# A change to a kernel

A Trainium2 kernel in raw Bass. Each change is traced through the code before it is run; then its result is given, and at the end why.

## The inputs

From the reference program:

~~~python
D_MODEL = 1024
BATCH = 1
SEQ = 256
DEPTH = 1
MIX_WIDTH = D_MODEL
RWKV_WIDTH = MIX_WIDTH // 2
POOL_WIDTH = MIX_WIDTH - RWKV_WIDTH
HEAD_SIZE = 64
N_HEADS = RWKV_WIDTH // HEAD_SIZE
D_DECAY_LORA = max(32, int(round(1.8 * RWKV_WIDTH ** 0.5 / 32)) * 32)
D_AAA_LORA = max(32, int(round(1.8 * RWKV_WIDTH ** 0.5 / 32)) * 32)
D_GATE_LORA = max(32, int(round(0.6 * RWKV_WIDTH ** 0.8 / 32)) * 32)
POOL_WINDOWS = (2, 4, 8, 16)
N_POOL_GROUPS = len(POOL_WINDOWS)
POOL_GROUP = POOL_WIDTH // N_POOL_GROUPS
D_FF = 256 * ((8 * D_MODEL // 3 + 255) // 256)
SPLIT_SIZES = (RWKV_WIDTH, RWKV_WIDTH, RWKV_WIDTH, D_DECAY_LORA, D_AAA_LORA, D_GATE_LORA, POOL_WIDTH)
RWKV_COLS = sum(SPLIT_SIZES[:6])
IN_COLS = sum(SPLIT_SIZES)
RMS_EPS = 1e-6
GN_EPS = 64e-5
L2_EPS = 1e-12
MIX_WIDTH_2 = D_MODEL
HEAD_DIM = 64
SWA_Q_HEADS = 8
SWA_KV_HEADS = 2
SWA_GROUP = SWA_Q_HEADS // SWA_KV_HEADS
WINDOW = 128
BLOCK = 128
DIFF_HEADS = 4
DIFF_VDIM = 2 * HEAD_DIM
Q_BLOCK = 128
def setup_inputs(seed=0):
    out = dict(first_inputs(seed))
    for name, value in second_inputs(seed + 1).items():
        if name != "x":
            out[name + "_2"] = value
    return out
def setup_inputs(seed=0):
    import zlib
    import numpy as np
    out = dict(_drawn_inputs(seed))
    spreads = {}
    factors = {'w_lora_up': 5.965,
     'a0': 3.165,
     'ln_b': 2.758,
     'g_mix_2': 3.094,
     'sinks_2': 8.0,
     'g_diff_2': 5.406,
     'g_cross_2': 8.0,
     'g_mem_2': 8.0,
     'g_mlp_2': 9.703,
     'g_final_2': 7.953}
    for name, (base, spread) in spreads.items():
        noise = np.random.default_rng([zlib.crc32(name.encode()), seed]).standard_normal(out[name].shape)
        drawn = base * np.exp(spread * noise) if base else spread * noise
        out[name] = __import__('jax').numpy.asarray(drawn.astype(out[name].dtype))
    for name, factor in factors.items():
        out[name] = (out[name] * factor).astype(out[name].dtype)
    return out
~~~

## The kernel

This version passes the check below. Parts that the changes do not touch are left out, as marked.

~~~python
import math
from contextlib import ExitStack
import numpy as np
import concourse.bass as bass
from concourse import mybir
F32 = mybir.dt.float32
F32R = mybir.dt.float32r
I32 = mybir.dt.int32
ALU = mybir.AluOpType
ACT = mybir.ActivationFunctionType
AX_X = mybir.AxisListType.X
P = 128
# ... lines 13 to 36 left out
LEAD = 4
# ... lines 38 to 42 left out
B_CKV = B_FFN2 + 3 * FC
N_CKV = 2 * KC
B_WIN2 = B_CKV + N_CKV
N_WIN2 = 18
B_WOUT2 = B_WIN2 + N_WIN2
# ... lines 48 to 103 left out
def build(nc, t, out):
    ctx = ExitStack()
    with ctx:
# ... lines 107 to 201 left out
        QKV = ar(0, N_WIN2, T)
# ... lines 203 to 273 left out
        c_low, c_sum, ct_mm, ct_ev = \
            sems("c_low c_sum ct_mm ct_ev")
# ... lines 276 to 306 left out
        VALUE_BANKS = [6 + i % 2 for i in range(N_CKV - 1)] + [6]
# ... lines 308 to 325 left out
        def _(sp):
# ... lines 327 to 379 left out
            for i in range(N_CKV):
                load(B_CKV + i, 0, cols("w_ckv_2", i * P))
            for i, k in enumerate(COLS2):
                load(B_WIN2 + i, 0, cols("w_in_2", k * P))
# ... lines 384 to 406 left out
        def _(pe):
# ... lines 408 to 830 left out
            def attention():
                def turn_value(i):
                    pe.wait_ge(c_sum, i + 1)
                    k = i - KC
                    if k >= 2:
                        pe.wait_ge(ct_ev, k if i == N_CKV - 1 else k - 1)
# ... lines 837 to 840 left out
                for i in range(N_CKV):
                    if i == 2:
                        pe.wait_ge(x_upd, 4 * 3)
                    if i == N_CKV - 1:
                        pe.wait_ge(c_sum, i - 1)
                        norm_t("mix2")
                    elif i >= 4:
                        pe.wait_ge(c_sum, i - 3)
# ... lines 849 to 859 left out
                def scores(p):
# ... lines 861 to 864 left out
                    elif p == 4:
                        pe.wait_ge(q_sum, N_WIN2)
# ... lines 867 to 918 left out
                for i in range(N_WIN2):
                    if i >= 3:
                        pe.wait_ge(q_sum, i - 2)
                    if i == 0:
                        pe.wait_ge(ct_ev, KC - 2)
                        first_units(B_WIN2, PS[U_BANKS[0]], PS[U_BANKS[1]], "mix2", 1, True)
                    elif i == 1:
                        turn_memory(N_CKV - 1)
                    else:
                        if i == 3:
                            pe.wait_ge(ct_ev, KC)
                        a_unit_summed(B_WIN2 + i, PS[U_BANKS[i]])
# ... lines 931 to 956 left out
                turn_value(N_WIN2 - 1, 4, 7)
# ... lines 958 to 965 left out
                    last.then_inc(odt_mm, 1)
                scores(5)
                pe.wait_ge(sc_sum, 8)
                for n in range(NT):
                    pe.wait_ge(yt_ready, N_MIXED + (4 if n else 1))
                    b_half(B_WOUT2, 0, XT[:, OUT2_ROWS[0], :], n, start=True)
                turn(3)
                turn(4)
                output(1)
                turn(5)
                turn(6)
                output(2)
                turn(7)
                turn(8)
                for n in (1, 0):
                    pe.wait_ge(pt_ev, 7 if n else 9)
                    for h in range(8):
                        o = PS[6 + n][:, 64 * h:64 * h + 64]
                        kv = slice(64 * (h // 4), 64 * (h // 4) + 64)
                        if n:
                            j, m = 2 * (h % 2) + h // 4, (h // 2) % 2
                            mm(o, pt(j, m, 0), VT2[:, 0, kv], stop=False)
                            last = mm(o, pt(j, m, 1), VT2[:, 1, kv], start=False)
                        else:
                            last = mm(o, pt(4 + h % 2, h // 2, 0), VT2[:, 0, kv])
                    last.then_inc(pv_mm, 1)
                b_half(B_WOUT2 + 3, 0, XT[:, OUT2_ROWS[3], :], 0)
                pe.wait_ge(os_norm, 3)
                pe.wait_ge(pt_ev, 9)
                for b in range(2):
                    for c in (2 * b, 2 * b + 1):
                        for n in range(NT):
                            last = pe.transpose(PS[4 + b][:, (c % 2) * T + n * P:(c % 2) * T + (n + 1) * P],
                                                OSN[:, n, c * P:(c + 1) * P], ident)
                    last.then_inc(odt_mm, 1)
                b_half(B_WOUT2 + 3, 0, XT[:, OUT2_ROWS[3], :], 1)
                for i in range(4, KC):
                    output(i)
            def cross():
                norm_t("cross")
                def scores(h):
                    pe.wait_ge(c_sum, N_CKV + 2 * h + 2)
                    for n in range(NT):
                        for k in range(2):
                            last = mm(PS[h][:, n * T:(n + 1) * T], CQ[:, 2 * h + k, n * P:(n + 1) * P],
                                      CK[:, 2 * h + k, :], start=(k == 0), stop=(k == 1))
                    last.then_inc(sc_mm, 1)
                def turn(h):
                    pe.wait_ge(cp_ready, h + 1)
                    pe.wait_ge(pt_ev, 9 + h)
                    for kb in range(2):
                        for n in range(NT):
                            last = pe.transpose(PS[7][:, kb * T + n * P:kb * T + (n + 1) * P],
                                                CSC[:, h, n * T + kb * P:n * T + (kb + 1) * P], ident)
                    last.then_inc(pt_mm, 1)
                def heads_out(h):
                    pe.wait_ge(pt_ev, 9 + h + 1)
                    if h == 3:
                        pe.wait_ge(yt_ready, N_MIXED + KC + 2)
                    for d in range(2):
                        for kb in range(2):
                            last = mm(PS[4 + h % 3][:, d * T:(d + 1) * T],
                                      CVT[:, kb, h * 2 * P + d * P:h * 2 * P + (d + 1) * P],
                                      CPT[:, h, kb * T:(kb + 1) * T], start=(kb == 0), stop=(kb == 1))
                    last.then_inc(pv_mm, 1)
                def output(c):
                    pe.wait_ge(yt_ready, N_MIXED + KC + c + 1)
                    if c < KC - 1:
                        b_unit(B_CO + c, 0, XT[:, c, :], start=(c == 0))
                    else:
                        b_last(B_CO + c, XT[:, c, :])
                for i in range(KC):
                    if i >= 3:
                        pe.wait_ge(c_sum, N_CKV + i - 2)
                    if i == 0:
                        first_units(B_CQ, PS[C_BANKS[0]], PS[C_BANKS[1]], "cross", 0)
                        pe.wait_ge(x_upd, 4 * 5)
                    elif i > 1:
                        a_unit(B_CQ + i, 0, PS[C_BANKS[i % 3]])
                    if i in (2, 4, 6):
# ... lines 1046 to 1053 stand in the diff
                turn(3)
                pe.wait_ge(sc_exp, 12 + 4)
                output(0)
                heads_out(3)
                for c in range(1, KC):
                    output(c)
            def mlp():
                def up(j, n, dn=0, dj=0, after=None):
                    if j >= 3:
                        pe.wait_ge(r_ready, j - 2 + dj)
                    a_unit(B_MLP + n, dn, PS[4 + j % 3], after)
                def down(j, n, dn=0, dj=0, **k):
                    pe.wait_ge(r_ready, j + 1 + dj)
                    b_unit(B_MLP + n, dn, H[:, j % 3, :], **k)
                up(0, 0, after="mlp")
                up(1, 1)
                down(0, 2, start=True)
                up(2, 3)
                down(1, 4)
                up(3, 5)
                down(2, 6)
                with pe.Fori(0, 9) as i:
                    for k in range(3):
                        up(4 + k, 7 + 2 * k, i * 6, i * 3)
                        down(3 + k, 8 + 2 * k, i * 6, i * 3)
                up(31, 61)
                down(30, 62)
                pe.wait_ge(r_ready, FC2)
                b_last(B_MLP + 63, H[:, 31 % 3, :])
            pe.wait_ge(warm_set, 2)
            warm_up(4)
            pe.wait_ge(const_in, 16)
            pe.wait_ge(first_in, 16)
            pe.transpose(PS[7][:, 0:KC], FIRST, ident[0:KC, 0:KC]).then_inc(vec_tp, 1)
            warm_up(5)
            pe.wait_ge(vec_ready, 1)
            norm_t("ffn1")
            warm_up(8)
            ffn(B_FFN1, 0)
            pe.wait_ge(vec_ready, 2)
            norm_t("mix")
            pe.wait_ge(x_upd, 4 * 1)
            mix()
            norm_t("ffn2")
            pe.wait_ge(x_upd, 4 * 2)
            ffn(B_FFN2, 1)
            attention()
            cross()
            norm_t("mlp")
            pe.wait_ge(x_upd, 4 * 6)
            mlp()
        @block.scalar
        def _(act):
            def split_hi(n, i=None):
                if RAW <= n < 2 * RAW:
                    act.wait_ge(rawx_full[n - RAW], 16)
                else:
                    c = 16 * (n // RAW + (n < RAW))
                    act.wait_ge(raw_full[n % RAW], c if i is None else i * (16 * RING // RAW) + c)
                if n >= RING:
                    act.wait_ge(unit_used, n - RING + 1 if i is None else i * RING + (n - RING + 1))
                act.activation(whi[:, n % RING, :], raw_of(n), ACT.Copy).then_inc(hi_ready, 1)
            splits = Count()
            def split_to(n):
                while splits.n < min(n, N_UNITS):
                    split_hi(splits.n)
                    splits.next()
            def norm_sums(q, src, upd, tiles=range(NT)):
                if q and 0 in tiles:
                    act.activation(SMALL[:, 346 + q:347 + q], con("eps"), ACT.Sqrt)
                for tt in tiles:
                    if upd:
                        act.wait_ge(x_upd, 4 * (upd - 1) + 2 * tt + 2)
                    if q == 0:
                        act.wait_ge(x_in[tt], 16)
                    if q + tt:
                        act.wait_ge(ss, 2 * q + tt)
                    act.activation(SQJ, src[:, tt, :], ACT.Square, accum_out=SS[:, tt:tt + 1]).then_inc(ss, 1)
                    act.wait_ge(ss, 2 * q + tt + 1)
                    act.activation(MS[:, tt:tt + 1], SS[:, tt:tt + 1], ACT.Sqrt, scale=1.0 / D,
# ... lines 1134 to 1146 left out
            def ffn(b, f):
# ... lines 1148 to 1191 left out
                split_to(b + LEAD)
# ... lines 1193 to 1203 left out
                if f:
                    split_to(B_CKV + LEAD)
                    norm_hi("mem", "g_mem_2")
                    norm_sums(3, MEMX, 0)
            def low(i, n, bank, dst, sem_low, sem_sum, base=0):
                split_to(n + LEAD + 1)
# ... lines 1210 to 1213 left out
            def mix():
# ... lines 1215 to 1237 left out
                for i in range(N_WIN):
                    split_to(min(B_WIN + i + LEAD + 1, B_WOUT + RAW))
# ... lines 1240 to 1343 left out
                pooling(1)
                sixth(1)
                rest_of(0)
                across(1)
                split_to(B_WOUT + RING)
                def outward(c):
                    act.wait_ge(s_y_mm, c + 1)
                    act.activation(YO[:, :, c * P:(c + 1) * P], four(PS[7][:, :]), ACT.Copy).then_inc(s_y_ev, 1)
                def deviation(c):
                    act.wait_ge(var_mm, c + 1)
                    act.activation(GVR[0:8, c, :], PS[6 - 2 * c][0:8, 0:P], ACT.Sqrt, scale=1.0 / 64,
                                   bias=con("eps_group", 8)).then_inc(gn_std, 1)
                def upper(c):
                    act.wait_ge(y_val, c + 1)
                    act.activation(XT[:, 0:4, c * P:(c + 1) * P], YO[:, :, c * P:(c + 1) * P], ACT.Copy).then_inc(y_hi, 1)
                for c in range(NT):
                    if c:
                        rest_of(c)
                    act.wait_ge(s_u_mm, c + 1)
                    act.activation(RU[c][:, 1, :], PS[5][:, :], ACT.Copy).then_inc(s_u_ev, 1)
                    if c:
                        split_to(B_WOUT + RING + 1)
                        deviation(0)
                    outward(c)
                upper(0)
                split_to(B_WOUT + RING + 2)
                deviation(1)
                upper(1)
                for c in range(2, LEAD + 1 + KC - RING - 1):
                    split_to(B_WOUT + RING + c + 1)
            def attention():
                row_scale(RRB_MEM, PS[6], RRB_N["mem"])
                for i in range(N_CKV):
                    if i == N_CKV - 1:
                        split_to(B_CKV + i + LEAD + 1)
                        value(i - 2)
                        act.wait_ge(unit_used, B_CKV + N_CKV)
                        norm_hi("mix2", "g_mix_2")
                    low(i, B_CKV + i, PS[Q_BANKS[i % 4]], CLOW, c_low, c_sum)
                    if i == 1:
                        norm_sums(4, X, 3)
                    if i == 4:
                        norm_sums(5, X, 4)
                    if i == 8:
                        row_scale(RRB_ATT, PS[6], RRB_N["mix2"])
                    if KC <= i - 2 < N_CKV - 3:
                        value(i - 2)
                value(N_CKV - 2)
                def exponents(k):
                    j = ORDER[k]
                    kind, n, maps = JOBS[j]
                    act.wait_ge(sc_max, k + 1)
                    nk = (n + 1) * P
                    for m in range(len(maps)):
                        e = SC[:, j, m * nk:(m + 1) * nk]
                        q = 4 * j + m
                        done = m == len(maps) - 1 and kind == "diff"
                        ins = act.activation(e, e, ACT.Exp, bias=NMX[:, q:q + 1], accum_out=SUM[:, q:q + 1])
                        if done:
                            ins.then_inc(sc_exp, 1)
                    if kind == "swa":
                        q = slice(4 * j, 4 * j + len(maps))
                        act.activation(ESK[:, q], ESK[:, q], ACT.Exp).then_inc(sc_exp, 1)
                def turned(k):
                    act.wait_ge(pt_mm, k + 1)
                    act.activation(PTS[:, GROUPS[k], :], PS[TURN_BANKS[k]][:, :], ACT.Copy).then_inc(pt_ev, 1)
                def value_turned(i, n, bank):
                    at = 0 if COLS2[i] == 5 else COLS2[i] - 13
                    act.wait_ge(vt_mm, n + 1)
                    for tt in range(NT):
                        ins = act.activation(VT2[:, tt, at * P:(at + 1) * P], PS[bank][:, tt * P:(tt + 1) * P], ACT.Copy,
                                             scale=RR[:, tt:tt + 1])
                    ins.then_inc(vt_ev, 1)
                def squares(n):
                    act.wait_ge(pv_mm, 2 - n)
                    for h in range(4):
                        ins = act.activation(ODJ[:, (4 * n + h) * P:(4 * n + h + 1) * P], PS[2 + n][:, h * P:(h + 1) * P],
                                             ACT.Square, accum_out=ODS[:, 4 * n + h:4 * n + h + 1])
                    ins.then_inc(od_ss, 1)
                for i in range(N_WIN2):
# ... lines 1424 to 1430 stand in the diff
                    if i in ROPED:
                        r = ROPED.index(i)
                        act.wait_ge(unit_used, B_WIN2 + i + 1)
                        if r >= 2:
                            act.wait_ge(rope_sin, r - 1)
                        for a, b in ((0, 1), (1, 0), (2, 3), (3, 2)):
                            ins = act.activation(SWP[QUADRANTS[a], r % 2, :], PS[U_BANKS[i]][QUADRANTS[b], 0:T], ACT.Copy)
                        ins.then_inc(q_copy, 1)
                    if i == 1:
                        act.wait_ge(lam_arg, 1)
                        act.activation(LEXP, LDOT, ACT.Exp).then_inc(lam_exp, 1)
                    if i == 13:
                        act.wait_ge(rope_done, 9)
                        act.activation(KSW[TOP, :], QKV[BOTTOM, 4, :], ACT.Copy)
                        act.activation(KSW[BOTTOM, :], QKV[TOP, 4, :], ACT.Copy).then_inc(ksw_ready, 1)
                    if i - 2 in VALUES:
                        value_turned(i - 2, VALUES.index(i - 2), 3)
                    if i in EXP_AT:
                        exponents(EXP_AT[i])
# ... lines 1450 to 1456 stand in the diff
                act.activation(ODS, ODS, ACT.Sqrt, scale=1.0 / P, bias=con("eps_block")).then_inc(od_std, 1)
                value_turned(N_WIN2 - 1, 4, 7)
                act.activation(SMALL[:, 359:360], con("eps"), ACT.Exp)
                for h in range(4):
                    act.wait_ge(odt_mm, h // 2 + 1)
                    ins = act.activation(XT[:, 4 + h, 0:T], PS[2 + h // 2][:, (h % 2) * T:(h % 2 + 1) * T], ACT.Copy,
                        scale=GD8)
# ... lines 1464 to 1470 stand in the diff
                exponents(11)
                for k in range(5, 9):
                    turned(k)
                split_to(B_WOUT2 + RING)
                for c in range(4):
                    act.wait_ge(odt_mm, 2 + c // 2 + 1)
                    ins = act.activation(XT[:, c, 0:T], PS[4 + c // 2][:, (c % 2) * T:(c % 2 + 1) * T], ACT.Copy)
                    if c % 2:
                        ins.then_inc(o_hi, 1)
                for c in range(KC - 1):
                    split_to(B_WOUT2 + c + LEAD + 1)
            def value(i):
                k = i - KC
                act.wait_ge(ct_mm, k + 1)
                for tt in range(NT):
                    ins = act.activation(CVT[:, tt, k * P:(k + 1) * P], PS[VALUE_BANKS[i]][:, tt * P:(tt + 1) * P], ACT.Copy,
                                         scale=RMEM[:, tt:tt + 1])
                ins.then_inc(ct_ev, 1)
            def cross():
                def exponents(h):
                    act.wait_ge(sc_max, 12 + h + 1)
                    for n in range(NT):
                        q = 2 * h + n
                        ins = act.activation(CSC[:, h, n * T:(n + 1) * T], PS[h][:, n * T:(n + 1) * T], ACT.Exp,
                                             scale=RQ16[:, n:n + 1], bias=CNM[:, q:q + 1], accum_out=CSUM[:, q:q + 1])
                    ins.then_inc(sc_exp, 1)
                def turned(h):
                    act.wait_ge(pt_mm, 9 + h + 1)
                    act.activation(CPT[:, h, :], PS[7][:, :], ACT.Copy).then_inc(pt_ev, 1)
                def heads_hi(h):
                    act.wait_ge(pv_mm, 4 + h + 1)
                    for d in range(2):
                        ins = act.activation(XT[:, 2 * h + d, 0:T], PS[4 + h % 3][:, d * T:(d + 1) * T], ACT.Copy)
                    ins.then_inc(o_hi, 1)
                norm_hi("cross", "g_cross_2")
                split_to(B_CQ + LEAD)
                for i in range(KC):
                    low(i, B_CQ + i, PS[C_BANKS[i % 3]], CLOW, c_low, c_sum, N_CKV)
                    if i == 1:
                        norm_sums(6, X, 5, [0])
                    if i == 2:
                        norm_sums(6, X, 5, [1])
                    if i in (3, 5, 7):
                        exponents((i - 3) // 2)
                    if i in (5, 7):
                        turned((i - 5) // 2)
                exponents(3)
                turned(2)
                heads_hi(0)
                heads_hi(1)
                turned(3)
                heads_hi(2)
                split_to(B_CO + RING)
                heads_hi(3)
                for c in range(KC - 1):
                    split_to(B_CO + c + LEAD + 1)
            def mlp():
                def chunk(j, i=None):
                    dj, dn = (0, 0) if i is None else (i * 3, i * 6)
                    q = j % 3
                    def next_split(k):
                        n = B_MLP + 2 * j + LEAD + k
                        if n < N_UNITS:
                            split_hi(n, i)
                    act.wait_ge(unit_used, B_MLP + max(0, 2 * j - 1) + 1 + dn)
                    if j >= 3:
                        act.wait_ge(r_sum, j - 2 + dj)
                    act.activation(UL[:, q, :], PS[4 + q][:, T:2 * T], ACT.Copy).then_inc(r_low, 1)
                    act.wait_ge(h_val, 2 * FC + j + 1 + dj)
                    if j >= 3:
                        act.wait_ge(unit_used, B_MLP + 2 * (j - 3) + 2 + 1 + dn)
                    act.activation(H[:, q, 0:T], HS[:, q, :], ACT.Copy).then_inc(r_hi, 1)
                    next_split(0)
                    next_split(1)
                split_to(B_MLP + LEAD)
                chunk(0)
                chunk(1)
                norm_sums(7, X, 6, [0])
                chunk(2)
                norm_sums(7, X, 6, [1])
# ... lines 1551 to 1570 left out
            split_to(B_WIN + LEAD)
# ... lines 1572 to 1575 left out
            split_to(B_FFN2 + LEAD)
# ... lines 1577 to 1583 left out
        def _(dve):
# ... lines 1585 to 1593 left out
            def split_to(n):
                while splits.n < min(n, N_UNITS):
                    split_lo(splits.n)
                    splits.next()
# ... lines 1598 to 1688 left out
            def ffn(b, f):
# ... lines 1690 to 1727 left out
                split_to(b + LEAD)
# ... lines 1729 to 1747 left out
                if f:
                    split_to(B_CKV + LEAD)
                    norm_lo("mem", "g_mem_2")
                update_x(2 * f + 1, b + 66, f + 1)
            def mix():
# ... lines 1753 to 1789 left out
                for i in range(N_WIN):
                    split_to(min(B_WIN + i + LEAD + 1, B_WOUT))
# ... lines 1792 to 1995 left out
            def attention():
                norm_scale(3, nth=RRB_N["mem"], rr=RMEM)
                dve.wait_ge(gain_in, 16)
                for i in range(N_CKV):
                    split_to(B_CKV + i + LEAD + 1)
                    if i == N_CKV - 1:
# ... lines 2002 to 2006 left out
                    dve.tensor_tensor(CK[:, i, :] if k < 0 else CTM[:, i % 2, :], PS[Q_BANKS[i % 4]][:, 0:T],
                        CLOW[:, i % 2, :], add).then_inc(c_sum, 1)
                    if k < 0:
                        if i == 0:
                            dve.wait_ge(rrb_ready, RRB_N["mem"])
                        dve.wait_ge(c_sum, i + 1)
# ... lines 2013 to 2071 left out
                for i in range(N_WIN2):
                    if i < N_WIN2 - 1:
                        split_to(B_WIN2 + i + LEAD + 1)
                    bank, k = PS[U_BANKS[i]], COLS2[i]
                    if i in VALUES:
                        dve.wait_ge(unit_used, B_WIN2 + i + 1)
# ... lines 2078 to 2108 left out
                split_to(B_WIN2 + N_WIN2 + LEAD)
# ... lines 2110 to 2130 left out
                for c in range(KC - 1):
                    split_to(B_WOUT2 + c + LEAD + 1)
                update_x(4, B_WOUT2 + KC)
            def cross():
# ... lines 2135 to 2154 left out
                split_to(B_CQ + LEAD)
                for i in range(KC):
                    split_to(B_CQ + i + LEAD + 1)
# ... lines 2158 to 2165 left out
                    dve.wait_ge(c_low, N_CKV + i + 1)
                    dve.tensor_tensor(CQ[:, i, :], PS[C_BANKS[i % 3]][:, 0:T], CLOW[:, i % 2, :], add).then_inc(c_sum, 1)
# ... lines 2168 to 2176 left out
                for c in range(KC - 1):
                    split_to(B_CO + c + LEAD + 1)
                update_x(5, B_CO + KC)
            def mlp():
                def chunk(j, i=None):
                    dj = 0 if i is None else i * 3
                    q = j % 3
                    def next_split(k):
                        n = B_MLP + 2 * j + LEAD + k
# ... lines 2186 to 2197 left out
                split_to(B_MLP + LEAD)
# ... lines 2199 to 2220 left out
            split_to(B_WIN + LEAD)
            mix()
            norm_lo("ffn2", "ffn2_norm")
            split_to(B_FFN2 + LEAD)
# ... lines 2225 to 2302 left out
~~~

## The check

Each version is built for the chip and then run in the instruction-level simulator with its race detector on. The run must end, and the outputs must be finite and agree with the reference within bounds. A version can fail by a data race, a semaphore race, a deadlock, NaN or inf, wrong values, a read of memory that it has not written, or a refusal by the build. The simulator fills memory that was never written with NaN and refuses most reads of bytes that still belong to an earlier tile. The race detector takes semaphore waits and drains, with what follows from them, as order. Queue order serves between TensorE's matmuls and transposes, except in the row-tile case below; on another engine it does not order a compute instruction's write after an earlier compute instruction's read, whatever the distance. It also counts as data races, when nothing orders them, two engines on one PSUM bank and 32-partition quadrant, reads included; two matmuls from different row tiles of one tiling mode into one bank and quadrant; and two Pool instructions in which different Q7 cores both read or both write the same 16 partitions, the cores being counted from each operand's start partition. A wait on an engine's compute instruction covers its earlier compute instructions. Most reads of SBUF or PSUM bytes last written under another tensor's name are refused, padding included.

## Change 1, to the kernel above

~~~diff
--- before.py
+++ after.py
@@ -1046,8 +1046,9 @@
                         scores(i // 2 - 1)
                     if i in (5, 7):
                         turn((i - 5) // 2)
+                pe.wait_ge(c_sum, N_CKV + 7)
+                heads_out(0)
                 scores(3)
-                heads_out(0)
                 turn(2)
                 heads_out(1)
                 heads_out(2)
@@ -1424,7 +1425,7 @@
                     split_to(B_WIN2 + min(i, N_WIN2 - 2) + LEAD + 1)
                     if i == 0:
                         act.wait_ge(c_sum, N_CKV)
-                    if i == 2:
+                    if i == 1:
                         value(N_CKV - 1)
                     if i == 16:
                         act.activation(SMALL[:, 358:359], con("eps"), ACT.Sqrt)
@@ -1450,7 +1451,6 @@
                     if i in TURN_AT:
                         turned(TURN_AT[i])
                 turned(2)
-                split_to(B_WIN2 + N_WIN2 + LEAD)
                 squares(1)
                 squares(0)
                 act.wait_ge(od_ss, 2)
@@ -1464,7 +1464,8 @@
                     if h % 2:
                         ins.then_inc(o_hi, 1)
                 for k in range(6, 10):
-                    exponents(k)
+                    split_to(B_WIN2 + N_WIN2 + LEAD)
+                exponents(k)
                 turned(3)
                 turned(4)
                 exponents(10)
~~~

### Trace

1. The hunks in order.
 - PE `cross`: `heads_out(0)` moves before `scores(3)`, behind a new `pe.wait_ge(c_sum, N_CKV + 7)`. It writes PS[4], and `scores(3)` writes PS[3].
 - ACT `attention`: `value(N_CKV - 1)` moves from i == 2 to i == 1. It touches `ct_mm`, PS[6], CVT and `ct_ev`.
 - ACT: `split_to(B_WIN2 + N_WIN2 + LEAD)` is removed before `squares(1)`. It touches whi and `hi_ready`.
 - ACT: that split becomes the body of `for k in range(6, 10):`, and `exponents(k)` is dedented out of the loop. It touches SC, SUM, ESK and `sc_exp`.

2. Does `heads_out(0)` hang or collide in its new place? It waits `pt_ev, 9 + 0 + 1` = 10. ACT runs `turned(0)` at i == 5 and raises it once PE's `turn(0)` is done, which PE issues at its own i == 5. Neither needs `scores(3)`. The bank is PS[4 + 0 % 3] = PS[4]. Waiting for `c_sum` 16 + 7 = 23 covers the DVE sums of query units 0 to 6, and DVE waits on `c_low` before each sum, so ACT's low copies are covered too. Unit 7 uses `C_BANKS[7 % 3]` = `C_BANKS[1]`. The definition of `C_BANKS` is left out; if it starts at bank 4, unit 6 is the last user of PS[4] and the wait fits exactly. `scores(3)` still waits `N_CKV + 8` = 24 before `heads_out(1)` takes PS[5]. No failure follows from printed lines.

3. Can `value(15)` at i == 1 block ACT for ever? It has k = 15 - 8 = 7 and waits `ct_mm` 8, which the last memory turn supplies. PE issues `turn_memory(N_CKV - 1)` at its own i == 1, after `first_units` for units 0 and 1. The printed `turn_value` form asks for `ct_ev` 7 at the last unit. ACT reached 7 in `value(N_CKV - 2)`, before the loop. The splits for units 0 and 1 were made by then: at i = 1 ACT has called `split_to(B_WIN2 + 6)`. PE's i == 3 wait for `ct_ev` 8 is met sooner. PS[6] is read after the matmul's own count and before `ct_ev` rises. This closes.

4. Does removing the earlier split starve PE? The last trip, i = 17, calls `split_to(B_WIN2 + 16 + 5)` = B_WIN2 + 21, covering indices up to B_WIN2 + 20. With N_WIN2 = 18 that includes B_WOUT2 + 0 to + 2. The removed call goes to B_WIN2 + 22, adding only B_WOUT2 + 3. PE uses that unit in `b_half(B_WOUT2 + 3, ...)`, well after `turn(3)`. ACT now makes it after the four `odt_mm` copies, whose two `odt_mm` increments PE gives before `scores(5)`. The delay itself is harmless.

5. What does the new loop execute? For k = 6, 7, 8 and 9 it calls `split_to` with one constant. The first call advances `splits.n`; the other three find `while splits.n < min(n, N_UNITS)` false. Python leaves k = 9, so `exponents(9)` runs once. Calls 6, 7 and 8 are never emitted.

6. What goes missing with them? Each call issues `act.activation(e, e, ACT.Exp, ..., accum_out=SUM[:, q:q + 1])` for its job and gives one `sc_exp` increment, on the last diff map or on the ESK activation. Three jobs therefore keep raw scores in SC, their SUM columns get no accumulator output here, and three increments vanish.

7. Counting `sc_exp`: the passing code has calls 0 to 5 through `EXP_AT` (its table is left out, but call 6 follows and `act.wait_ge(sc_max, k + 1)` numbers them), then 6 to 9, then 10 and 11. That is 12, plus 4 in `cross`, which agrees with PE's `pe.wait_ge(sc_exp, 12 + 4)`. Now attention gives 6 + 1 + 2 = 9, and with cross the total is at most 13. No later printed ACT code raises `sc_exp`. PE's wait for 16 can never be met, so `output(0)`, `heads_out(3)` and the whole `mlp()` on PE never run.

8. Is there an earlier stop? After `exponents(9)` the count is 7, and ACT sits in `turned(3)` on `pt_mm` 4, then `turned(4)` on 5. Calls 10 and 11 come only after those. DVE's normalisation lines are left out. If DVE waits k + 1 for call k, it passes call 6 on the wrong increment and stops at call 7, which wants 8. It might then read a SUM column of the skipped job, a possible unwritten read or NaN before the stall. Whether SUM was initialised, and how DVE orders maxima against sums, cannot be read from printed lines.

9. Ranking: the missing three increments are certain on every schedule and leave PE waiting for 16 against at most 13, with a likely earlier stall inside attention. An unwritten SUM read or NaN met first is possible but rests on omitted DVE lines. The first three hunks show no fault in printed code. The forecast is a hang caused by the dedented `exponents(k)`.

Verdict before the run: it deadlocks (chance of passing: 1 in 100).

### Result

The version deadlocked.

~~~text
DeadlockException: Deadlock detected!
simulate(): machine quiescent with 28 timeline(s) still parked — deadlock:
  core 0 I-3515: parked on SemWait { wait: SyncWait { sync_type: semaphore, id: 224, ant_name: Some("sc_exp"), wait_mode: sem_ge_imm, wait_value: Some(8), wait_reg: None }, receive_overhead_ns: 12 }
  core 0 I-358: parked on SemWait { wait: SyncWait { sync_type: semaphore, id: 103, ant_name: Some("lo_ready"), wait_mode: sem_ge_imm, wait_value: Some(197), wait_reg: None }, receive_overhead_ns: 0 }
  core 0 I-5470: parked on SemWait { wait: SyncWait { sync_type: semaphore, id: 226, ant_name: Some("pt_mm"), wait_mode: sem_ge_imm, wait_value: Some(5), wait_reg: None }, receive_overhead_ns: 8 }
  core 0 I-7206: parked on SemWait { wait: SyncWait { sync_type: semaphore, id: 224, ant_name: Some("sc_exp"), wait_mode: sem_ge_imm, wait_value: Some(8), wait_reg: None }, receive_overhead_ns: 7 }
[cut]
~~~

## Trying a fix

Step 8, with steps 5 to 7, found this fault: `sc_exp` stands at 7 while two waits want 8, and ACT's `turned(4)` is parked on `pt_mm` 5. The repair must restore calls 6, 7 and 8, keeping the split at its later place.

~~~diff
--- before.py
+++ after.py
@@ -1464,7 +1464,7 @@
                     if h % 2:
                         ins.then_inc(o_hi, 1)
+                split_to(B_WIN2 + N_WIN2 + LEAD)
                 for k in range(6, 10):
-                    split_to(B_WIN2 + N_WIN2 + LEAD)
-                exponents(k)
+                    exponents(k)
                 turned(3)
                 turned(4)
~~~

Calls 6 to 9 bring `sc_exp` to 10, calls 10 and 11 to 12, and `cross` to 16, so the count closes. The run already got past the `odt_mm` copies with the split behind them, so that delay is safe. What the stall hid is the earlier `heads_out(0)` in `cross`: if `C_BANKS[1]` were bank 4, its write could collide with unit 7. The bank order implied by `4 + h % 3` makes that unlikely. Chance of passing: 90 in 100.

The patched version passed the check.

The pass confirms that, with calls 6 to 8 restored, every wait is met; the patched version was not run on a chip. The patch cures the fault, adds no wait and takes back only the dedent of `exponents(k)` and the repeated split call; the split stays behind the `odt_mm` copies. The forecast's view of `C_BANKS` was a guess at a left-out line. No run tested the first three hunks alone, so none is separately proven.

## Why change 1 failed

The deciding rule is that a Python loop emits only what stands in its body, and the increments that a call carries are emitted only with it: a wait for at least a count needs increments that add up to at least that count. Before the change `exponents(k)` stood inside `for k in range(6, 10):`, which protected these lines. The repeated split did no harm, because `splits.n` already stood at its target. By the code's semaphore counts a chip would hang as well, since the waits are unsatisfiable; not run.

The trace in hindsight. The forecast was right. Steps 5 to 7 decided it, and they hold. Step 8 named the nearer stop, and the message shows ACT parked in `turned(4)`, the second of the two places that the step gave.

Step 8 was conditional on left-out DVE lines; step 2 made its exact fit conditional on `C_BANKS` starting at bank 4; step 7 inferred calls 0 to 5 without the `EXP_AT` table. The failing run reported the stall and no unwritten read or NaN before it. The first three hunks and the later split stay in the patched version, which passed, so steps 2, 3 and 4 agree with the simulator.

To carry over. When an edit moves a statement in or out of a Python loop that emits instructions, list the calls emitted before and after, and recount the increments each one carried against every later wait on that semaphore.
